# A change to a kernel

A Trainium2 kernel in raw Bass. Each change is traced through the code before it is run; then its result is given, and at the end why.

## The inputs

From the reference program:

~~~python
D_MODEL = 1024
BATCH = 1
SEQ = 2048
DEPTH = 1
POOL_WINDOWS = (2, 4, 8, 16)
POOL_GROUP = D_MODEL // 16
D_A = POOL_GROUP * len(POOL_WINDOWS)
N_HEADS = 8
HEAD_DIM = 64
D_B = N_HEADS * HEAD_DIM
Q_BLOCK = 128
SSM_GROUP = 16
D_C = D_MODEL // 4
SSM_GROUPS = D_C // SSM_GROUP
SSM_STATE = 64
DT_MIN = 0.001
DT_MAX = 0.1
DEEPNORM_ALPHA = (2.0 * DEPTH) ** 0.25
DEEPNORM_BETA = (8.0 * DEPTH) ** -0.25
LN_EPS = 1e-5
N_BRANCHES = 3
IN_SIZES = (D_A, D_A,
            D_B, D_B, D_B,
            N_HEADS,
            D_B,
            D_C, D_C,
            N_BRANCHES * D_MODEL)
IN_SPLITS = tuple(int(v) for v in np.cumsum(IN_SIZES)[:-1])
D_IN = int(sum(IN_SIZES))
F_OFFSET = D_A * 2 + D_B * 3
kernel_name = "hybrid_pool_fox_s5_gated_deepnorm"
~~~

The reference program's inputs, by name, type and shape:

~~~text
x: float32 [1, 2048, 1024]
w_in: float32 [1, 1024, 6152]
b_in: float32 [1, 6152]
pool_w: float32 [1, 4, 64, 64]
pool_scale: float32 [1, 256]
ssm_a_re: float32 [1, 16, 64]
ssm_a_im: float32 [1, 16, 64]
ssm_log_dt: float32 [1, 16]
ssm_b_re: float32 [1, 16, 64, 16]
ssm_b_im: float32 [1, 16, 64, 16]
ssm_c_re: float32 [1, 16, 16, 64]
ssm_c_im: float32 [1, 16, 16, 64]
ssm_d: float32 [1, 256]
w_glu: float32 [1, 256, 256]
b_glu: float32 [1, 256]
w_up_a: float32 [1, 256, 1024]
w_up_b: float32 [1, 512, 1024]
w_up_c: float32 [1, 256, 1024]
w_out: float32 [1, 1024, 1024]
ln_g: float32 [1, 1024]
ln_b: float32 [1, 1024]
~~~

## The kernel

This version passes the check below. Parts that the changes do not touch are left out, as marked.

~~~python
from contextlib import ExitStack
import numpy as np
import concourse.bass as bass
from concourse import mybir
F32 = mybir.dt.float32
F32R = mybir.dt.float32r
BF16 = mybir.dt.bfloat16
ACT = mybir.ActivationFunctionType
ALU = mybir.AluOpType
AX_X = mybir.AxisListType.X
P = 128
D = 1024
S = 2048
KT = D // P
HALF = S // 2
BANK = 512
NCH = HALF // BANK
WINDOWS = (2, 4, 8, 16)
HEADS = 8
HD = 64
D_B = HEADS * HD
D_C = D // 4
GROUPS, GC = 16, 16
# ... lines 24 to 37 left out
BLOCK, YG = 2 * P, 4
KEPT_BYTES = 4 * 2 * (16 + S // 2)
# ... lines 40 to 44 left out
class Kept:
    def __init__(self, nc, ctx, early_at):
        homes = [nc.sbuf_base + i * KEPT_BYTES for i in range(5)]
        homes.append(homes[4] + 8 * HALF)
        ctx.enter_context(nc.sbuf_tensor("kept", [P, KEPT_BYTES + 2 * HALF + 3 * BANK], F32))
        def at(name, home, shape, dt=F32, skip=0):
            return nc.alloc_sbuf_tensor_at(name, shape, dt, offset=homes[home] + skip)
        def sem(name):
            return ctx.enter_context(nc.semaphore(name))
# ... lines 54 to 57 left out
        self.k_ll = at("k_ll", 0, [P, S], F32R)
        self.q_st = at("q_st", 1, [P, S], F32R)
        self.f_row = at("f_row", 2, [P, S])
        self.vT = at("vT", 3, [HD, S])
        self.q_tmp = at("q_tmp", 3, [P, S], F32R)
# ... lines 63 to 66 left out
        self.zout = [at(f"zout{i}", 4, [P, HALF], skip=4 * i * HALF) for i in range(2)]
        self.s_sb0 = at("s_sb0", 4, [P, S])
        self.x_t = [at(f"x_t{m}", 4, [P, D], skip=4 * m * D) for m in range(2)]
# ... lines 70 to 76 stand in the diff
        self.wu_hi = nc.alloc_sbuf_tensor_at("wu_hi", [P, KT, KT, P], F32R, offset=self.wu_at)
        self.early_raw = nc.alloc_sbuf_tensor_at("early_raw", [P, EARLY, KT, P], F32, offset=early_at)
        self.early_lo = [nc.alloc_sbuf_tensor_at(f"wu_lo{i}", [P, KT, P], F32R, offset=early_at + i * KT * P * 4)
                         for i in range(EARLY)]
        self.kq_loaded, self.v_loaded, self.row_loaded = sem("kq_loaded"), sem("v_loaded"), sem("row_loaded")
        self.mix_loaded = [sem(f"mix_loaded{g}") for g in range(YG)]
        self.prod, self.y_high, self.y_split = sem("prod"), sem("y_high"), sem("y_split")
# ... lines 84 to 90 stand in the diff
            return ctx.enter_context(nc.sbuf_tensor(name, shape, dt))
        def sem(name):
            return ctx.enter_context(nc.semaphore(name))
        wf_raw = sb("wf_raw", [P, KT, HEADS])
        wf_st = sb("wf_st", [P, KT, P], F32R)
# ... lines 96 to 101 left out
        pool_w = sb("pool_w", [P, 2, P])
# ... lines 103 to 116 left out
        toep = sb("toep", [P, GROUPS, P])
        kern = xw[0:GC, :, 0:P]
        fcum = m_in[0:HEADS].rearrange("p g c -> p (g c)")
# ... lines 120 to 132 left out
        one = sb("one", [HEADS, 1])
        tile_ps = [ctx.enter_context(nc.psum_tensor(f"tile_ps{i}", [P, HALF], F32)) for i in range(2)]
# ... lines 135 to 150 stand in the diff
        for hf in range(2):
            first = (("pool", 4), ("in_table", 4), ("kern", 4), ("v", 4))
# ... lines 153 to 165 left out
        def _(sp):
            def load_w(row, n):
                sp.dma_start(w_raw[n % 2][:], row).then_inc(w_loaded[n % 2], 16)
# ... lines 169 to 188 stand in the diff
                    sp.dma_start(bias[:], io["b_tiles"][:, 0:T_HALF]).then_inc(f_loaded, 16)
                    for dst, src in SMALL:
                        sp.dma_start(dst, src).then_inc(consts, 16)
# ... lines 192 to 210 left out
                with sp.Fori(0, T_QKV // 2 - 1) as i:
                    for u in range(2):
                        sp.wait_ge(tile_done, i * 2 + (n0 + T_QKV0 + u + 1))
                        load_w(w_rows[bass.ds(i * (2 * P) + (T_QKV0 + u + 2) * P, P)], u)
                        store(scr["qkvT"][bass.ds(i * (2 * P) + u * P, P)], hf, u, i * 2 + (n0 + T_QKV0 + u))
# ... lines 216 to 222 stand in the diff
                    store(scr["qkvT"][(T_QKV - 2 + u) * P:(T_QKV - 1 + u) * P], hf, u, n)
        @block.scalar
        def _(act):
# ... lines 226 to 247 stand in the diff
                if hf == 0:
                    act.wait_ge(consts, n_consts)
                    act.activation(dt[:], dt[:], ACT.Exp).then_inc(disc_act, 1)
                    act.wait_ge(disc_arg, 1)
# ... lines 252 to 274 left out
                for j in range(2):
                    act.wait_ge(yT_in, 2 * (2 * hf + j + 1))
# ... lines 277 to 283 stand in the diff
                    act.activation(glu_v[:, e, :], glu_v[:, e, :], ACT.Sigmoid).then_inc(glu_sig, 1)
# ... lines 285 to 287 left out
        def _(dve):
            step = [0]
            def link(ins):
                step[0] += 1
                ins.then_inc(dve_step, 1)
                dve.wait_ge(dve_step, step[0])
            def split_w(par, n):
# ... lines 295 to 303 stand in the diff
                n = uses[name, hf] + i
                dve.wait_ge(aux_full, n + 1)
# ... lines 306 to 373 left out
            def state_inputs(hf):
# ... lines 375 to 385 left out
                dve.wait_ge(aux_free, uses["v", hf] + 4)
                dve.nop().then_inc(v_ready, 1)
            dve.memset(one[:], 1.0)
# ... lines 389 to 396 stand in the diff
                                      ALU.subtract).then_inc(f_split, 1)
# ... lines 398 to 513 left out
                for i in range(4):
# ... lines 515 to 517 left out
                    dve.wait_ge(yT_in, 4 * hf + i + 1)
# ... lines 519 to 527 stand in the diff
                    tile_from_end(2)
# ... lines 529 to 532 left out
        def _(pe):
            def open_bank(name, hf, i):
                n = uses[name, hf] + i
# ... lines 536 to 546 stand in the diff
                                             x[:, k, c * BANK:(c + 1) * BANK], start=(k == 0 and j == 0),
                                             stop=(k == KT - 1 and j == 2))
                last.then_inc(tile_done, 1)
# ... lines 550 to 572 left out
            def state_inputs(hf):
# ... lines 574 to 576 left out
                for i in range(4):
# ... lines 578 to 580 left out
                                         start=True, stop=True)
# ... lines 582 to 591 stand in the diff
                for i in range(T_ZA):
                    pe.wait_ge(tile_out, n0 + i + 1)
# ... lines 594 to 672 left out
        def _(pool):
# ... lines 674 to 754 left out
            def store_pooled(now, hf):
                pool.wait_ge(aux_free, uses["pool", hf] + 4)
                for i in range(2):
                    store_mix(i * P, now, pool_u[i][:, 16:], pool_stored)
# ... lines 759 to 768 stand in the diff
            for hf in range(2):
                now = slice(hf * HALF, (hf + 1) * HALF)
# ... lines 771 to 777 stand in the diff
                if hf == 0:
# ... lines 779 to 810 left out
def fill_plan():
# ... lines 812 to 815 left out
    counts = {s: FILL_BETWEEN for s in steps}
# ... lines 817 to 819 left out
    for t in range(Q_TILES):
# ... lines 821 to 826 stand in the diff
        before, done = done, done + counts[s]
# ... lines 828 to 833 left out
    return counts, ends, splits
Q_TILES = S // P
# ... lines 836 to 842 stand in the diff
    fill_counts, fill_ends, w_splits = fill_plan()
    with ExitStack() as ctx:
        def sb(name, shape, dt=F32):
            return ctx.enter_context(nc.sbuf_tensor(name, shape, dt))
        def sem(name):
            return ctx.enter_context(nc.semaphore(name))
        g_bias = sb("g_bias", [P, T_GATE])
        g_out, y_out = kept.g_out, kept.y_out
        k_hh = sb("k_hh", [P, S], F32R)
        k_ll, q_st, q_tmp, vT, f_row = kept.k_ll, kept.q_st, kept.q_tmp, kept.vT, kept.f_row
        v_st = sb("v_st", [P, Q_TILES, 2 * HD], F32R)
# ... lines 854 to 856 left out
        row_sum = sb("row_sum", [P, Q_TILES])
# ... lines 858 to 880 stand in the diff
            keys = (t + 1) * P
            return [(n0 + j, j * BANK, min(BANK, keys - j * BANK)) for j in range(-(-keys // BANK))]
        def splits(slot, last):
            return [j for j in w_splits[slot] if not (last and j == G_TILES)]
# ... lines 885 to 890 left out
        def _(sp):
            w_rows = io["w_tiles"].rearrange("m p (k c) -> (m p) k c", c=P)
            def load_w(first_row, par):
                sp.dma_start(gw_raw[par][:], w_rows[bass.ds(first_row, P)]).then_inc(gw_loaded[par], 16)
# ... lines 895 to 903 left out
            for phase in range(2):
# ... lines 905 to 916 left out
                for u in range(2):
# ... lines 918 to 925 left out
                    if phase == 1 and u == 0:
                        sp.wait_ge(s_full, HEADS * S_PIECES)
                        sp.wait_ge(y_stored, 16 * (HEADS * 8 - 7))
                        for g in range(YG):
                            for dst, src in ((kept.mix[g], scr["mixT"]), (kept.sil[g], scr["silT"])):
                                rows = src[g * (D // YG):(g + 1) * (D // YG)].rearrange("(k p) t -> p k t", p=P)
                                sp.dma_start(dst[:], rows[:, :, 0:BLOCK]).then_inc(kept.mix_loaded[g], 16)
                        sp.wait_ge(g_stored[0], 16 * (T_GATE + 2 * KT + 2))
                        sp.dma_start(kept.gate0[:], gates[0][:, :, 0:BLOCK]).then_inc(kept.gate0_loaded, 16)
# ... lines 935 to 943 stand in the diff
                for half in (slice(0, HD), slice(HD, P)):
                    pool.dma_start(k_ll[half].bitcast(F32), scr["qkvT"][bass.ds(q_row + D_B, HD)]).then_inc(kq_loaded, 16)
                    pool.dma_start(q_st[half].bitcast(F32), scr["qkvT"][bass.ds(q_row, HD)]).then_inc(kq_loaded, 16)
            def load_v(q_row):
                pool.dma_start(vT[:], scr["qkvT"][bass.ds(q_row + 2 * D_B, HD)]).then_inc(v_loaded, 16)
# ... lines 949 to 971 stand in the diff
        def phases(eng, before, body):
# ... lines 973 to 978 left out
        def _(act):
            def split_w(at, j):
                act.wait_ge(gw_loaded[j % 2], at(G_TILES * 8, 16 * (j // 2 + 1)))
                act.activation(gw_hi[j % 2][:], gw_raw[j % 2][:], ACT.Copy).then_inc(gw_split_hi, 1)
            def gates(at, in_phase, slot, last=False):
                for j in splits(slot, last):
                    split_w(at, j)
                for piece in fill_ends[slot]:
# ... lines 987 to 1003 stand in the diff
                    act.sem_inc(gw_split_hi, 1)
                    act.wait_ge(gb_loaded, 16)
                    act.activation(g_bias[:], g_bias[:], ACT.Copy, scale=0.5).then_inc(gb_half, 1)
                    act.wait_ge(gb_half, 1)
                else:
                    act.wait_ge(g_done, NCH * T_GATE)
                    for c in range(NCH):
                        for k in range(KT):
                            cols = slice(c * BANK, (c + 1) * BANK)
                            act.wait_ge(x2_loaded[c][k // 2], 16)
                            act.activation(x_hi[:, k, cols], x_raw[:, k, cols], ACT.Copy).then_inc(x2_hi, 1)
            def body(at, in_phase, last):
# ... lines 1016 to 1020 left out
                for t in range(Q_TILES):
                    act.wait_ge(max_ready, at(Q_TILES, t + 1))
                    row = s_sb[t % 2][:, 0:(t + 1) * P]
                    act.activation(row, row, ACT.Exp, bias=neg_max[t % 2][:],
# ... lines 1025 to 1031 stand in the diff
                        act.wait_ge(t_full, at(PT_USES, n + 3))
                        act.activation(pt_hi[:, k0 // P:(k0 + keys) // P, (t % 2) * P:(t % 2 + 1) * P],
# ... lines 1034 to 1048 stand in the diff
        @block.vector
        def _(dve):
            def split_w(at, j):
                dve.wait_ge(gw_split_hi, at(G_TILES, j + 1))
                dve.tensor_tensor(gw_lo[j % 2][:], gw_raw[j % 2][:], gw_hi[j % 2][:].bitcast(F32),
                                  ALU.subtract).then_inc(gw_split, 1)
            def logits(at, t):
                for j, (n, k0, keys) in enumerate(pieces(t)):
# ... lines 1057 to 1086 stand in the diff
                else:
                    for c in range(NCH):
                        for k in range(KT):
                            cols = slice(c * BANK, (c + 1) * BANK)
# ... lines 1091 to 1093 left out
            def body(at, in_phase, last):
# ... lines 1095 to 1101 left out
                dve.wait_ge(f_loaded, at(16, 16))
                logits(at, 0)
# ... lines 1104 to 1113 stand in the diff
                    for n, k0, keys in pieces(t):
                        dve.wait_ge(t_hi, at(PT_USES, n + 3))
# ... lines 1116 to 1123 stand in the diff
                        dve.tensor_tensor(kept.early_lo[i][:], kept.early_raw[:, i],
                                          kept.wu_hi[:, KT - 1 - i].bitcast(F32), ALU.subtract).then_inc(kept.wu_split, 1)
# ... lines 1126 to 1131 stand in the diff
            phases(dve, before, body)
        @block.tensor
        def _(pe):
# ... lines 1135 to 1146 left out
            def turn(at, t, fill):
                pe.wait_ge(p_ready, at(Q_TILES, t + 1))
                for j, (n, k0, keys) in enumerate(pieces(t)):
# ... lines 1150 to 1152 left out
                    for a in range(keys // P):
                        last = pe.transpose(t_ps[n % 2][:, a * P:(a + 1) * P],
                                            s_sb[t % 2][:, k0 + a * P:k0 + (a + 1) * P], ident[:])
# ... lines 1156 to 1174 stand in the diff
                    def fill(slot):
                        for _ in range(fill_counts[slot]):
# ... lines 1177 to 1191 left out
                            if r == 3 * KT - 1:
# ... lines 1193 to 1204 stand in the diff
                            last = pe.transpose(t_ps[b][:, t * HD:(t + 1) * HD], vT[:, k * P:(k + 1) * P],
                                                ident[0:HD, 0:HD])
                        last.then_inc(t_full, 1)
# ... lines 1208 to 1242 left out
def stage_merge(nc, io, scr, kept, out):
    with ExitStack() as ctx:
        def sb(name, shape, dt=F32):
            return ctx.enter_context(nc.sbuf_tensor(name, shape, dt))
        def sem(name):
            return ctx.enter_context(nc.semaphore(name))
# ... lines 1249 to 1266 left out
        wo_loaded = [sem(f"wo_loaded{i}") for i in range(KT // 2)]
        gate_loaded = [kept.gate0_loaded, *(sem(f"gate_loaded{i}") for i in range(1, RING))]
        mix_loaded, prod, y_high, y_split = kept.mix_loaded, kept.prod, kept.y_high, kept.y_split
# ... lines 1270 to 1279 stand in the diff
            body(0, True, False)
            with eng.Fori(1, BLOCKS - 1) as b:
# ... lines 1282 to 1366 left out
        def _(dve):
# ... lines 1368 to 1384 left out
            def moments(b, m):
                n = m + 1
                dve.wait_ge(h_sum, b * 2 + n)
                for c in range(2):
# ... lines 1389 to 1395 stand in the diff
                dve.tensor_scalar(var, var, EPS, None, ALU.add).then_inc(h_var, 1)
# ... lines 1397 to 1511 left out
            def load_x(b, m):
                pool.dma_start(x_t[m][:], io["x_tok"][bass.ds(b * BLOCK + m * P, P)]).then_inc(xt_loaded[m], 16)
# ... lines 1514 to 1536 left out
def prelude(nc, ident, ident_b, mask):
    with nc.semaphore("made") as made, nc.Block() as block:
        @block.gpsimd
        def _(pool):
# ... lines 1541 to 1544 left out
            for m in (ident, ident_b):
                pool.affine_select(out=m[:], in_=m[:], compare_op=ALU.not_equal, fill=1.0, base=0,
# ... lines 1547 to 1553 stand in the diff
        ident = ctx.enter_context(nc.sbuf_tensor("ident", [P, P], F32))
        mask = ctx.enter_context(nc.sbuf_tensor("mask", [P, P], BF16))
# ... lines 1556 to 1559 left out
        kept = Kept(nc, ctx, early_at)
        with ExitStack() as x_ctx:
            x_hi = x_ctx.enter_context(nc.sbuf_tensor("x_hi", [P, KT, HALF], F32R))
# ... lines 1563 to 1574 left out
    cols = np.concatenate([zc, za, ga, gb, gc, q, k, v, zg])
# ... lines 1576 to 1604 left out
    io = {n: nc.dram_tensor(f"in_{n}", a.shape, F32, kind="ExternalInput").ap() for n, a in arrays.items()}
# ... lines 1606 to 1609 left out
~~~

## The check

Each version is built for the chip and then run in the instruction-level simulator with its race detector on. The run must end, and the outputs must be finite and agree with the reference within bounds. A version can fail by a data race, a semaphore race, a deadlock, NaN or inf, wrong values, a read of memory that it has not written, or a refusal by the build. The simulator fills memory that was never written with NaN and refuses most reads of bytes that still belong to an earlier tile. The race detector takes semaphore waits and drains, with what follows from them, as order. Queue order serves between TensorE's matmuls and transposes, except in the row-tile case below; on another engine it does not order a compute instruction's write after an earlier compute instruction's read, whatever the distance. It also counts as data races, when nothing orders them, two engines on one PSUM bank and 32-partition quadrant, reads included; two matmuls from different row tiles of one tiling mode into one bank and quadrant; and two Pool instructions in which different Q7 cores both read or both write the same 16 partitions, the cores being counted from each operand's start partition. A wait on an engine's compute instruction covers its earlier compute instructions. Most reads of SBUF or PSUM bytes last written under another tensor's name are refused, padding included.

## Change 1, to the kernel above

~~~diff
--- before.py
+++ after.py
@@ -70,7 +70,7 @@
         self.sig = at("sig", 5, [P, HALF])
         self.bx, self.by = (at(n, 5, [P, GROUPS, GC], skip=4 * (HALF + i * GROUPS * GC)) for i, n in enumerate(("bx", "by")))
         self.g_out = [at(f"g_out{i}", 5, [P, BANK], skip=4 * i * BANK) for i in range(NCH)]
-        self.y_out = [at(f"y_out{i}", 5, [HD, 2 * P], skip=4 * (2 * BANK + i * 2 * P)) for i in range(2)]
+        self.y_out = [at(f"y_out{i}", 5, [P, 2 * P], skip=4 * (2 * BANK + i * 2 * P)) for i in range(2)]
         self.ln_g = at("ln_g", 5, [P, D])
         self.gate0 = nc.alloc_sbuf_tensor_at("gate0", [P, 3, BLOCK], F32, offset=early_at - 12 * BLOCK)
         self.wu_at = early_at - 12 * BLOCK - 4 * KT * KT * P
@@ -84,7 +84,7 @@
         self.wu_high, self.wu_split = sem("wu_high"), sem("wu_split")
         self.z_stored = [sem(f"z_stored{i}") for i in range(2)]
         self.g_stored = [sem(f"g_stored{i}") for i in range(NCH)]
-        self.last_y_stored, self.gate0_loaded = sem("last_y_stored"), sem("gate_loaded0")
+        self.last_y_stored, self.gate0_loaded, self.passed = sem("last_y_stored"), sem("gate_loaded0"), sem("passed")
 def stage_project(nc, io, scr, kept, ident, x_hi, x_lo, x_raw, w_hi, w_lo, w_raw):
     with ExitStack() as ctx:
         def sb(name, shape, dt=F32):
@@ -135,16 +135,18 @@
         aux_ps = [ctx.enter_context(nc.psum_tensor(f"aux_ps{i}", [P, BANK], F32)) for i in range(4)]
         x_loaded = [sem(f"x_loaded{k}") for k in range(KT)]
         w_loaded = [sem(f"w_loaded{i}") for i in range(2)]
+        first_hi, first_split = sem("first_hi"), sem("first_split")
+        x_late = [sem(f"x_late{k}") for k in range(KT // 2)]
         z_stored = kept.z_stored
-        (x_split_hi, x_split, w_split_hi, w_split, f_loaded, f_zero, f_split_hi, f_split, f_low, consts, pool_w_zero, pool_w_in,
+        (x_split_hi, x_split, w_split_hi, w_split, f_loaded, zeroed, f_split_hi, f_split, f_low, consts, pool_w_in,
          tile_done, tile_out, sig_ready, aux_full, aux_free, pool_stored, glu_stored, dve_step, pool_step, x_used,
-         disc_act, disc_arg, coefs, in_table, out_table, kern_ready, toep_zero, toep_set,
+         disc_act, disc_arg, coefs, in_table, out_table, kern_ready, toep_set,
          pooled, v_ready, zc_out, zc_stored, u_loaded, scanned, glu_in, glu_sig, glu_out, yT_in, gelu_done, f_arg, f_exp, f_ln,
          f_done, f_stored) = (
             sem(n) for n in (
-                "x_split_hi", "x_split", "w_split_hi", "w_split", "f_loaded", "f_zero", "f_split_hi", "f_split", "f_low", "consts",
-                "pool_w_zero", "pool_w_in", "tile_done", "tile_out", "sig_ready", "aux_full", "aux_free",
-                "pool_stored", "glu_stored", "dve_step", "pool_step", "x_used", "disc_act", "disc_arg", "coefs", "in_table", "out_table", "kern_ready", "toep_zero", "toep_set", "pooled",
+                "x_split_hi", "x_split", "w_split_hi", "w_split", "f_loaded", "zeroed", "f_split_hi", "f_split", "f_low", "consts",
+                "pool_w_in", "tile_done", "tile_out", "sig_ready", "aux_full", "aux_free",
+                "pool_stored", "glu_stored", "dve_step", "pool_step", "x_used", "disc_act", "disc_arg", "coefs", "in_table", "out_table", "kern_ready", "toep_set", "pooled",
                 "v_ready", "zc_out", "zc_stored", "u_loaded", "scanned", "glu_in", "glu_sig", "glu_out", "yT_in", "gelu_done", "f_arg",
                 "f_exp", "f_ln", "f_done", "f_stored"))
         uses, at = {}, 0
@@ -169,20 +171,24 @@
             def store(dst, hf, u, n):
                 sp.wait_ge(tile_out, n + 1)
                 sp.dma_start(dst[:, hf * HALF:(hf + 1) * HALF], zout[u][:]).then_inc(z_stored[u], 16)
-            def load_x(hf):
+            def load_x():
                 for k in range(KT):
-                    if hf == 1:
-                        sp.wait_ge(x_used, k + 1)
-                    sp.dma_start(x_raw[:, k, :],
-                                 io["xT"][k * P:(k + 1) * P, hf * HALF:(hf + 1) * HALF]).then_inc(x_loaded[k], 16)
+                    sp.wait_ge(x_used, k + 1)
+                    sp.dma_start(x_raw[:, k, :], io["xT"][k * P:(k + 1) * P, HALF:]).then_inc(x_loaded[k], 16)
             w_rows = io["w_tiles"].rearrange("m p (k c) -> (m p) k c", c=P)
             def row(i):
                 return w_rows[i * P:(i + 1) * P]
+            def load_first():
+                load_w(row(0), 0)
+                for k in range(KT):
+                    sp.dma_start(x_raw[:, k, 0:BANK], io["xT"][k * P:(k + 1) * P, 0:BANK]).then_inc(x_loaded[k], 16)
+                for k in range(0, KT, 2):
+                    rows = io["xT"][k * P:(k + 2) * P].rearrange("(k p) t -> p k t", p=P)
+                    sp.dma_start(x_raw[:, k:k + 2, BANK:HALF], rows[:, :, BANK:HALF]).then_inc(x_late[k // 2], 16)
             for hf in range(2):
                 n0 = hf * T_HALF
                 if hf == 0:
-                    load_w(row(0), 0)
-                    load_x(0)
+                    load_first()
                     load_w(row(1), 1)
                     sp.dma_start(wf_raw[:], io["w_f"]).then_inc(f_loaded, 16)
                     sp.dma_start(f_bias[:], io["b_f"]).then_inc(f_loaded, 16)
@@ -216,7 +222,7 @@
                 for u in range(2):
                     n = n0 + T_HALF - 2 + u
                     if hf == 0 and u == 1:
-                        load_x(1)
+                        load_x()
                     if hf == 0 or u == 0:
                         sp.wait_ge(tile_done, n + 1)
                         load_w(row(u + hf * T_HALF), n + 2)
@@ -226,22 +232,33 @@
             def split_w(par, loaded):
                 act.wait_ge(w_loaded[par], loaded)
                 act.activation(w_hi[par][:], w_raw[par][:], ACT.Copy).then_inc(w_split_hi, 1)
-            def split_x(hf, ks):
+            def split_first():
+                w_half = slice(0, KT // 2)
+                act.wait_ge(w_loaded[0], 16)
+                act.activation(w_hi[0][:, w_half], w_raw[0][:, w_half], ACT.Copy).then_inc(first_hi, 1)
+                for c in range(NCH):
+                    for k in range(KT):
+                        cols = slice(c * BANK, (c + 1) * BANK)
+                        act.wait_ge(x_late[k // 2] if c else x_loaded[k], 16)
+                        act.activation(x_hi[:, k, cols], x_raw[:, k, cols], ACT.Copy).then_inc(x_split_hi, 1)
+                        if c == 0 and k == 1:
+                            w_half = slice(KT // 2, KT)
+                            act.activation(w_hi[0][:, w_half], w_raw[0][:, w_half], ACT.Copy).then_inc(w_split_hi, 1)
+            def split_x(ks):
                 for k in ks:
-                    act.wait_ge(x_loaded[k], 16 * (hf + 1))
-                    if hf == 1 and k < KT - 1:
+                    act.wait_ge(x_loaded[k], 32)
+                    if k < KT - 1:
                         act.wait_ge(x_used, KT + k + 1)
-                    elif hf == 1:
+                    else:
                         act.wait_ge(tile_done, T_HALF)
                     act.activation(x_hi[:, k, :], x_raw[:, k, :], ACT.Copy).then_inc(x_split_hi, 1)
             for hf in range(2):
                 n0 = hf * T_HALF
                 if hf == 0:
-                    split_w(0, 16)
-                    split_x(0, range(KT))
+                    split_first()
                     split_w(1, 16)
                     act.wait_ge(f_loaded, 48)
-                    act.wait_ge(f_zero, 1)
+                    act.wait_ge(zeroed, 1)
                     act.activation(wf_st[:, :, 0:HEADS], wf_raw[:], ACT.Copy).then_inc(f_split_hi, 1)
                 for i in range(2):
                     split_w(i, 8 * n0 + 32)
@@ -277,7 +294,7 @@
                     act.activation(yT[:, j, :], yT[:, j, :], ACT.Gelu_apprx_tanh).then_inc(gelu_done, 1)
                 if hf == 0:
                     split_w(0, 8 * T_HALF + 16)
-                    split_x(1, range(KT))
+                    split_x(range(KT))
                     split_w(1, 8 * T_HALF + 16)
                 for e in range(2):
                     act.wait_ge(glu_in, 2 * (2 * hf + e + 1))
@@ -295,9 +312,25 @@
                 dve.wait_ge(w_split_hi, n + 1)
                 dve.tensor_tensor(w_lo[par][:], w_raw[par][:], w_hi[par][:].bitcast(F32),
                                   ALU.subtract).then_inc(w_split, 1)
-            def split_x(hf, ks):
+            def split_first():
+                w_half = slice(0, KT // 2)
+                dve.wait_ge(first_hi, 1)
+                dve.tensor_tensor(w_lo[0][:, w_half], w_raw[0][:, w_half], w_hi[0][:, w_half].bitcast(F32),
+                                  ALU.subtract).then_inc(first_split, 1)
+                for c in range(NCH):
+                    for k in range(KT):
+                        cols = slice(c * BANK, (c + 1) * BANK)
+                        dve.wait_ge(x_split_hi, c * KT + k + 1)
+                        dve.tensor_tensor(x_lo[:, k, cols], x_raw[:, k, cols], x_hi[:, k, cols].bitcast(F32),
+                                          ALU.subtract).then_inc(x_split, 1)
+                        if c == 0 and k == 1:
+                            w_half = slice(KT // 2, KT)
+                            dve.wait_ge(w_split_hi, 1)
+                            dve.tensor_tensor(w_lo[0][:, w_half], w_raw[0][:, w_half], w_hi[0][:, w_half].bitcast(F32),
+                                              ALU.subtract).then_inc(w_split, 1)
+            def split_x(ks):
                 for k in ks:
-                    dve.wait_ge(x_split_hi, hf * KT + k + 1)
+                    dve.wait_ge(x_split_hi, NCH * KT + k + 1)
                     dve.tensor_tensor(x_lo[:, k, :], x_raw[:, k, :], x_hi[:, k, :].bitcast(F32),
                                       ALU.subtract).then_inc(x_split, 1)
             def bank(name, hf, i):
@@ -389,8 +422,7 @@
             for hf in range(2):
                 n0 = hf * T_HALF
                 if hf == 0:
-                    split_w(0, 0)
-                    split_x(0, range(KT))
+                    split_first()
                     split_w(1, 1)
                     dve.wait_ge(f_split_hi, 1)
                     dve.tensor_tensor(wf_st[:, :, F_LOW:F_LOW + HEADS], wf_raw[:], wf_st[:, :, 0:HEADS].bitcast(F32),
@@ -519,9 +551,9 @@
                     dve.nop().then_inc(aux_free, 1)
                 next_split(2 + hf)
                 if hf == 0:
-                    split_x(1, range(1))
+                    split_x(range(1))
                     tile_from_end(1)
-                    split_x(1, range(1, KT))
+                    split_x(range(1, KT))
                     next_split(1)
                     glu_combine()
                 else:
@@ -536,11 +568,24 @@
                 if n >= 4:
                     pe.wait_ge(aux_free, n - 3)
                 return aux_ps[n % 4]
-            def project(par, n, hf=None):
+            def project_first():
+                for c in range(NCH):
+                    for k in range(KT):
+                        cols = slice(c * BANK, (c + 1) * BANK)
+                        if c == 0 and k == 0:
+                            pe.wait_ge(first_split, 1)
+                        if c == 0 and k == KT // 2:
+                            pe.wait_ge(w_split, 1)
+                        pe.wait_ge(x_split, c * KT + k + 1)
+                        for j, (w, x) in enumerate(((w_hi, x_hi), (w_lo, x_hi), (w_hi, x_lo))):
+                            last = pe.matmul(tile_ps[0][:, cols], w[0][:, k, :], x[:, k, cols], start=(k == 0 and j == 0),
+                                             stop=(k == KT - 1 and j == 2))
+                last.then_inc(tile_done, 1)
+            def project(par, n, new_x=False):
                 pe.wait_ge(w_split, n + 1)
                 for k in range(KT):
-                    if hf is not None:
-                        pe.wait_ge(x_split, hf * KT + k + 1)
+                    if new_x:
+                        pe.wait_ge(x_split, NCH * KT + k + 1)
                     for j, (w, x) in enumerate(((w_hi, x_hi), (w_lo, x_hi), (w_hi, x_lo))):
                         for c in range(NCH):
                             last = pe.matmul(tile_ps[par][:, c * BANK:(c + 1) * BANK], w[par][:, k, :],
@@ -582,10 +627,11 @@
                     last.then_inc(aux_full, 1)
             for hf in range(2):
                 n0 = hf * T_HALF
-                if hf == 1:
+                if hf == 0:
+                    project_first()
+                else:
                     pe.wait_ge(tile_out, n0 - 1)
-                project(0, n0, hf)
-                if hf == 1:
+                    project(0, n0, True)
                     pe.wait_ge(tile_out, n0)
                 project(1, n0 + 1)
                 forget_logits(hf)
@@ -759,10 +805,10 @@
             for rows, c, v in ((slice(0, 64), 0, -1.0), (slice(64, P), 0, 1.0), (slice(0, 64), 1, 1.0),
                                (slice(64, P), 1, -1.0)):
                 link(pool.memset(sgn[rows, c:c + 1], v))
-            pool.memset(wf_st[:].bitcast(F32), 0.0).then_inc(f_zero, 1)
-            pool.memset(toep[:], 0.0).then_inc(toep_zero, 1)
-            pool.memset(pool_w[:], 0.0).then_inc(pool_w_zero, 1)
-            pool.wait_ge(pool_w_zero, 1)
+            pool.memset(wf_st[:].bitcast(F32), 0.0).then_inc(zeroed, 1)
+            pool.memset(toep[:], 0.0).then_inc(zeroed, 1)
+            pool.memset(pool_w[:], 0.0).then_inc(zeroed, 1)
+            pool.wait_ge(zeroed, 3)
             for w in range(4):
                 a = 64 * (w % 2)
                 pool.dma_start(pool_w[a:a + 64, w // 2, a:a + 64], io["pool_w"][w]).then_inc(pool_w_in, 16)
@@ -771,7 +817,7 @@
                 if hf == 0:
                     tables()
                     pool.wait_ge(kern_ready, 1)
-                    pool.wait_ge(toep_zero, 1)
+                    pool.wait_ge(zeroed, 2)
                     for s in range(TAU):
                         pool.dma_start(toep[GC * s:GC * (s + 1), :, GC * s:P],
                                        kern[:, :, 0:P - GC * s]).then_inc(toep_set, 16)
@@ -821,6 +867,8 @@
         counts[t, 0] = rest * (t + 1) // Q_TILES - rest * t // Q_TILES
     for t, more in enumerate(FILL_SHORT):
         counts[t, 0] += more
+    counts[Q_TILES - 2, 0] -= FILL_LAST
+    counts[Q_TILES - 1, 0] += FILL_LAST
     ends, splits, done = {s: [] for s in slots}, {s: [] for s in slots}, 0
     splits["start"].append(1)
     for n, s in enumerate(slots):
@@ -836,7 +884,7 @@
 PHASE_HEADS = HEADS // 2
 G_TILES = T_GATE // PHASE_HEADS
 FILL_SHORT = (9, 6)
-FILL_START, FILL_END, FILL_TAIL, FILL_BETWEEN = 30, 16, 22, 3
+FILL_START, FILL_END, FILL_TAIL, FILL_BETWEEN, FILL_LAST = 30, 16, 22, 3, 3
 S_PIECES = sum(-(-(t + 1) // 4) for t in range(Q_TILES))
 PT_USES = 2 + S_PIECES
 def stage_attend(nc, io, scr, kept, ident, ident_b, mask, x_hi, x_lo, x_raw, gw_hi, gw_lo, gw_raw):
@@ -858,23 +906,24 @@
         row_inv = sb("row_inv", [P, Q_TILES])
         pt_hi = sb("pt_hi", [P, Q_TILES, 2 * P], F32R)
         pt_lo = sb("pt_lo", [P, Q_TILES, 2 * P], F32R)
-        o_low = sb("o_low", [HD, 2 * P])
+        o_low = sb("o_low", [P, 2 * P])
         s_ps = [ctx.enter_context(nc.psum_tensor(f"s_ps{i}", [P, BANK], F32)) for i in range(3)]
         t_ps = [ctx.enter_context(nc.psum_tensor(f"t_ps{i}", [P, BANK], F32)) for i in range(2)]
-        o_ps = ctx.enter_context(nc.psum_tensor("o_ps", [P, 2, 2 * P], F32))
+        o_ps = ctx.enter_context(nc.psum_tensor("o_ps", [P, 2 * P], F32))
         g_ps = [ctx.enter_context(nc.psum_tensor(f"g_ps{i}", [P, BANK], F32)) for i in range(NCH)]
         gw_loaded = [sem(f"gw_loaded{i}") for i in range(2)]
-        passed = [sem(f"passed{i}") for i in range(3)]
+        passed = kept.passed
         g_stored, last_y_stored = kept.g_stored, kept.last_y_stored
         y_stored, y_free = sem("y_stored"), sem("y_free")
         x2_loaded = [[sem(f"x2_loaded{c}_{k}") for k in range(0, KT, 2)] for c in range(NCH)]
         x_lo_used, early_loaded = sem("x_lo_used"), sem("early_loaded")
-        (x2_hi, x2_split, gb_loaded, gb_half, gw_split_hi, gw_split, g_done, g_ready, k_hi,
-         k_lo, q_hi_tmp, q_hi, q_lo, s_full, s_free, max_ready, p_ready, t_full, t_hi, t_lo, inv_ready, o_full,
-         o_low_ready, o_sum, y_ready) = (
+        (x2_hi, x2_split, gb_loaded, gb_half, gw_split_hi, gw_split, g_done, g_ready, kq_high,
+         kq_low, s_full, s_free, max_ready, p_ready, t_full, t_hi, t_lo, inv_ready, o_full,
+         o_low_ready, o_sum, y_ready, inv_stored, inv_loaded) = (
             sem(n) for n in (
-                "x2_hi", "x2_split", "gb_loaded", "gb_half", "gw_split_hi", "gw_split", "g_done", "g_ready", "k_hi", "k_lo", "q_hi_tmp", "q_hi", "q_lo", "s_full", "s_free", "max_ready",
-                "p_ready", "t_full", "t_hi", "t_lo", "inv_ready", "o_full", "o_low_ready", "o_sum", "y_ready"))
+                "x2_hi", "x2_split", "gb_loaded", "gb_half", "gw_split_hi", "gw_split", "g_done", "g_ready", "kq_high", "kq_low", "s_full", "s_free", "max_ready",
+                "p_ready", "t_full", "t_hi", "t_lo", "inv_ready", "o_full", "o_low_ready", "o_sum", "y_ready", "inv_stored",
+                "inv_loaded"))
         kq_loaded, v_loaded, f_loaded = kept.kq_loaded, kept.v_loaded, kept.row_loaded
         def pieces(t):
             n0 = sum(-(-(a + 1) // 4) for a in range(t))
@@ -935,9 +984,9 @@
                     if phase == 0:
                         sp.wait_ge(g_done, (m0 + T_GATE - 1 + u) * 2)
                         load_w((T_HALF + u) * P, u)
-            sp.wait_ge(y_ready, HEADS * 8)
+            sp.wait_ge(y_ready, HEADS * 8 + 1)
             row = (HEADS - 1) * HD + 2 * P
-            sp.dma_start(scr["mixT"][row:row + HD, 14 * P:], y_out[1][:]).then_inc(last_y_stored, 16)
+            sp.dma_start(scr["mixT"][row:row + HD, 14 * P:], y_out[1][0:HD]).then_inc(last_y_stored, 16)
         @block.gpsimd
         def _(pool):
             def load_kq(q_row):
@@ -949,23 +998,24 @@
             def load_f(h):
                 pool.dma_start(f_row[:], scr["fcum"][bass.ds(h, 1)].partition_broadcast(P)).then_inc(f_loaded, 16)
             def store_y(h8, row, p):
-                pool.wait_ge(y_ready, h8 + (p + 1))
+                pool.wait_ge(y_ready, h8 + (p + 2))
                 pool.dma_start(scr["mixT"][bass.ds(row, HD), p * 2 * P:(p + 1) * 2 * P],
-                               y_out[p % 2][:]).then_inc(y_stored, 16)
+                               y_out[p % 2][0:HD]).then_inc(y_stored, 16)
                 pool.wait_ge(y_stored, h8 * 16 + 16 * (p + 1))
                 pool.sem_inc(y_free, 1)
             pool.sem_inc(y_free, 2)
             for u in range(2):
                 pool.wait_ge(kept.z_stored[u], 8 * 2 * (T_SIL + T_QKV))
             with pool.Fori(0, HEADS - 1) as h:
-                for p in range(6):
+                for p in range(5):
                     store_y(h * 8, h * HD + 2 * P, p)
                 pool.wait_ge(s_full, h * S_PIECES + S_PIECES)
                 load_kq(h * HD + HD)
-                store_y(h * 8, h * HD + 2 * P, 6)
+                store_y(h * 8, h * HD + 2 * P, 5)
                 load_v(h * HD + HD)
                 pool.wait_ge(s_free, h * S_PIECES + S_PIECES)
                 load_f(h + 1)
+                store_y(h * 8, h * HD + 2 * P, 6)
                 store_y(h * 8, h * HD + 2 * P, 7)
             for p in range(7):
                 store_y((HEADS - 1) * 8, (HEADS - 1) * HD + 2 * P, p)
@@ -987,17 +1037,31 @@
                     j, c = divmod(piece, NCH)
                     act.wait_ge(g_done, at(G_TILES * NCH, piece + 1))
                     act.wait_ge(g_stored[c], at(G_TILES * 16, 16 * (j + 1)))
-                    act.sem_inc(passed[0])
+                    act.sem_inc(passed)
                     act.activation(g_out[c][:], g_ps[c][:], ACT.Tanh, scale=0.5,
                                    bias=g_bias[:, bass.ds(in_phase(G_TILES, j), 1)]).then_inc(g_ready, 1)
             def low_rows(at, p):
                 act.wait_ge(o_full, at(8, p + 1))
-                act.activation(o_low[:], o_ps[HD:P, 0, :], ACT.Copy).then_inc(o_low_ready, 1)
-            def split_kq(loaded):
+                act.activation(o_low[0:HD], o_ps[HD:P, :], ACT.Copy).then_inc(o_low_ready, 1)
+            def factors_out(at, p):
+                act.wait_ge(inv_ready, at(8, p + 1))
+                act.dma_start(scr["inv"][bass.ds(at(8, p), 1)].rearrange("o (q a) -> q (o a)", a=2),
+                              row_inv[:, 2 * p:2 * p + 2]).then_inc(inv_stored, 16)
+            def factors_in(at, p):
+                if p >= 2:
+                    act.wait_ge(y_ready, at(8, p))
+                else:
+                    act.wait_ge(y_ready, at(8, 1))
+                act.wait_ge(inv_stored, at(128, 16 * (p + 1)))
+                act.dma_start(y_out[p % 2][HD:P], scr["inv"][bass.ds(at(8, p), 1)].partition_broadcast(HD)
+                              ).then_inc(inv_loaded, 16)
+            def split_kq(loaded, between=None):
                 act.wait_ge(kq_loaded, loaded)
-                act.activation(k_hh[:], k_ll[:].bitcast(F32), ACT.Copy).then_inc(k_hi, 1)
-                act.activation(q_tmp[HD:P], q_st[HD:P].bitcast(F32), ACT.Copy, scale=HD ** -0.5).then_inc(q_hi_tmp, 1)
-                act.activation(q_st[0:HD], q_st[0:HD].bitcast(F32), ACT.Copy, scale=HD ** -0.5).then_inc(q_hi, 1)
+                act.activation(k_hh[:], k_ll[:].bitcast(F32), ACT.Copy).then_inc(kq_high, 1)
+                if between:
+                    between()
+                act.activation(q_tmp[HD:P], q_st[HD:P].bitcast(F32), ACT.Copy, scale=HD ** -0.5).then_inc(kq_high, 1)
+                act.activation(q_st[0:HD], q_st[0:HD].bitcast(F32), ACT.Copy, scale=HD ** -0.5).then_inc(kq_high, 1)
             def before(phase):
                 if phase == 0:
                     split_kq(64)
@@ -1025,7 +1089,10 @@
                                    accum_out=row_sum[:, t:t + 1]).then_inc(p_ready, 1)
                     gates(at, in_phase, (t, 0), last)
                     if t % 2 == 0 and t >= 2:
+                        factors_out(at, t // 2 - 1)
                         low_rows(at, t // 2 - 1)
+                    if t % 2 == 1 and t >= 3:
+                        factors_in(at, t // 2 - 1)
                     for j, (n, k0, keys) in enumerate(pieces(t)):
                         if j:
                             gates(at, in_phase, (t, j), last)
@@ -1034,15 +1101,17 @@
                                        t_ps[n % 2][:, 0:keys].rearrange("p (k q) -> p k q", q=P),
                                        ACT.Copy).then_inc(t_hi, 1)
                 gates(at, in_phase, "end", last)
+                factors_out(at, 7)
                 if last:
                     act.wait_ge(early_loaded, 16 * EARLY)
                     for i in range(EARLY_SPLIT):
                         act.activation(kept.wu_hi[:, KT - 1 - i], kept.early_raw[:, i], ACT.Copy).then_inc(kept.wu_high, 1)
+                    factors_in(at, 7)
                     for g in range(YG):
                         act.wait_ge(kept.prod, g + 1)
                         act.activation(group(kept.y_hi, g), kept.mix[g][:], ACT.Copy).then_inc(kept.y_high, 1)
                 else:
-                    split_kq(at(64, 128))
+                    split_kq(at(64, 128), lambda: factors_in(at, 7))
                 low_rows(at, 7)
                 gates(at, in_phase, "tail", last)
             phases(act, before, body)
@@ -1057,30 +1126,38 @@
                     dve.wait_ge(s_full, at(S_PIECES, n + 1))
                     if t >= 2 and j == 0:
                         dve.wait_ge(t_full, at(PT_USES, pieces_to(t - 2) + 2))
-                    dve.sem_inc(passed[1])
+                    dve.sem_inc(passed)
                     dve.tensor_tensor_reduce(s_sb[t % 2][:, k0:k0 + keys], s_ps[n % 3][:, 0:keys],
                                              f_row[:, k0:k0 + keys], 1.0, -3e38, ALU.subtract, ALU.max,
                                              mx[t % 2][:, j:j + 1]).then_inc(s_free, 1)
                 dve.wait_ge(s_free, at(S_PIECES, pieces_to(t)))
                 dve.tensor_reduce(neg_max[t % 2][:], mx[t % 2][:, 0:len(pieces(t))], AX_X, ALU.max,
                                   negate=True).then_inc(max_ready, 1)
+            def add_rows(at, p):
+                dve.wait_ge(o_low_ready, at(8, p + 1))
+                dve.wait_ge(y_ready, at(8, p + 1))
+                dve.sem_inc(passed)
+                dve.tensor_tensor(o_low[HD:P], o_ps[0:HD, :], o_low[0:HD], ALU.add).then_inc(o_sum, 1)
             def output(at, p):
-                dve.wait_ge(o_low_ready, at(8, p + 1))
+                dve.wait_ge(o_sum, at(8, p + 2))
+                dve.wait_ge(inv_loaded, at(128, 16 * (p + 1)))
                 dve.wait_ge(y_free, at(8, p + 1))
                 y = y_out[p % 2]
-                dve.tensor_tensor(y[:], o_ps[0:HD, 0, :], o_low[:], ALU.add).then_inc(o_sum, 1)
-                dve.wait_ge(o_sum, at(8, p + 1))
-                dve.tensor_tensor(y[:], y[:], o_ps[0:HD, 1, :], ALU.mult).then_inc(y_ready, 1)
+                dve.tensor_tensor(y[0:HD].rearrange("d (a q) -> d a q", a=2),
+                                  o_low[HD:P].rearrange("d (a q) -> d a q", a=2),
+                                  y[HD:P].rearrange("d (q a) -> d a q", a=2), ALU.mult).then_inc(y_ready, 1)
             def split_kq(n):
-                dve.wait_ge(k_hi, n)
+                dve.wait_ge(kq_high, 3 * n - 2)
                 dve.tensor_tensor(k_ll[:], k_ll[:].bitcast(F32), k_hh[:].bitcast(F32),
-                                  ALU.subtract).then_inc(k_lo, 1)
-                dve.wait_ge(q_hi_tmp, n)
+                                  ALU.subtract).then_inc(kq_low, 1)
+                dve.wait_ge(kq_high, 3 * n - 1)
                 dve.scalar_tensor_tensor(q_st[HD:P], q_st[HD:P].bitcast(F32), HD ** -0.5, q_tmp[HD:P].bitcast(F32),
-                                         ALU.mult, ALU.subtract).then_inc(q_lo, 1)
+                                         ALU.mult, ALU.subtract).then_inc(kq_low, 1)
             def before(phase):
                 if phase == 0:
                     dve.sem_inc(gw_split, 1)
+                    dve.sem_inc(o_sum, 1)
+                    dve.sem_inc(y_ready, 1)
                     split_kq(1)
                     for u in range(2):
                         dve.wait_ge(kept.z_stored[u], 8 * 2 * (T_SIL + T_QKV))
@@ -1104,10 +1181,10 @@
                 for t in range(Q_TILES):
                     if t + 1 < Q_TILES:
                         logits(at, t + 1)
-                    for j in splits((t, 0), last):
-                        split_w(at, j)
                     if t % 2 == 0 and t >= 2:
-                        output(at, t // 2 - 1)
+                        if t >= 4:
+                            output(at, t // 2 - 2)
+                        add_rows(at, t // 2 - 1)
                     if t % 2 == 1:
                         dve.wait_ge(p_ready, at(Q_TILES, t + 1))
                         dve.reciprocal(row_inv[:, t - 1:t + 1], row_sum[:, t - 1:t + 1]).then_inc(inv_ready, 1)
@@ -1116,8 +1193,11 @@
                         part = (slice(None), slice(k0 // P, (k0 + keys) // P), slice((t % 2) * P, (t % 2 + 1) * P))
                         dve.tensor_tensor(pt_lo[part], t_ps[n % 2][:, 0:keys].rearrange("p (k q) -> p k q", q=P),
                                           pt_hi[part].bitcast(F32), ALU.subtract).then_inc(t_lo, 1)
+                    for j in splits((t, 0), last):
+                        split_w(at, j)
                 for j in splits("end", last):
                     split_w(at, j)
+                output(at, 6)
                 if last:
                     for i in range(EARLY_SPLIT):
                         dve.wait_ge(kept.wu_high, i + 1)
@@ -1126,6 +1206,7 @@
                     split_y(dve, kept, 0)
                 else:
                     split_kq(at(1, 2))
+                add_rows(at, 7)
                 output(at, 7)
                 for j in splits("tail", last):
                     split_w(at, j)
@@ -1156,19 +1237,13 @@
                     last.then_inc(t_full, 1)
             def values(at, p):
                 pe.wait_ge(t_lo, at(PT_USES, pieces_to(2 * p + 1) + 2))
-                if p:
-                    pe.wait_ge(y_ready, at(8, p))
+                pe.wait_ge(o_sum, at(8, p + 1))
                 last_key = 2 * p + 1
                 for k in range(last_key + 1):
                     q = slice(P, 2 * P) if k == last_key else slice(0, 2 * P)
                     for j, pt in enumerate((pt_hi, pt_lo)):
-                        pe.matmul(o_ps[:, 0, q], v_st[:, k, :], pt[:, k, q], start=(k == 0 and j == 0),
-                                  stop=(k == last_key and j == 1))
-                pe.wait_ge(inv_ready, at(8, p + 1))
-                pe.sem_inc(passed[2])
-                for a in range(2):
-                    last = pe.transpose(o_ps[0:HD, 1, a * P:(a + 1) * P],
-                                        row_inv[:, 2 * p + a:2 * p + a + 1].broadcast_to([P, HD]), ident[:])
+                        last = pe.matmul(o_ps[:, q], v_st[:, k, :], pt[:, k, q], start=(k == 0 and j == 0),
+                                         stop=(k == last_key and j == 1))
                 last.then_inc(o_full, 1)
             def head(at, phase):
                     filled = [0]
@@ -1193,12 +1268,11 @@
                                 mm.then_inc(g_done, 1)
                     if phase == 0:
                         fill("start")
-                    pe.wait_ge(k_lo, at(1, 1))
-                    pe.wait_ge(q_hi, at(1, 1))
-                    pe.wait_ge(q_lo, at(1, 1))
+                    pe.wait_ge(kq_high, at(3, 3))
+                    pe.wait_ge(kq_low, at(2, 2))
                     queries(at, 0)
                     pe.wait_ge(v_loaded, at(16, 16))
-                    pe.sem_inc(passed[2])
+                    pe.sem_inc(passed)
                     for b in range(2):
                         for t in range(8):
                             k = 8 * b + t
@@ -1270,10 +1344,10 @@
         wu_high, wu_split = kept.wu_high, kept.wu_split
         xt_loaded = [sem(f"xt_loaded{m}") for m in range(2)]
         out_stored = [sem(f"out_stored{m}") for m in range(2)]
-        (ln_loaded, passed, wo_high, wo_split, lifted, weighted, part_sum, merged,
+        (ln_loaded, wo_high, wo_split, lifted, weighted, part_sum, merged,
          m_high, m_split, h_full, h_sum, h_stats, h_mean, h_var, h_root, h_rstd, h_norm, h_scaled, h_out, h_part, tail, last_stored) = (
             sem(n) for n in (
-                "ln_loaded", "passed", "wo_high", "wo_split", "lifted",
+                "ln_loaded", "wo_high", "wo_split", "lifted",
                 "weighted", "part_sum", "merged", "m_high", "m_split", "h_full", "h_sum", "h_stats", "h_mean",
                 "h_var", "h_root", "h_rstd", "h_norm", "h_scaled", "h_out", "h_part", "tail", "last_stored"))
         def blocks(eng, body):
@@ -1389,7 +1463,7 @@
                     last = dve.bn_stats(stats[m][:, c, :], x_t[m][:, c * BANK:(c + 1) * BANK])
                 last.then_inc(h_stats, 1)
                 dve.wait_ge(h_stats, b * 2 + n)
-                dve.sem_inc(passed)
+                dve.sem_inc(kept.passed)
                 dve.bn_aggr(mean_var[m][:], stats[m][:]).then_inc(h_mean, 1)
                 dve.wait_ge(h_mean, b * 2 + n)
                 var = mean_var[m][:, 1:2]
@@ -1547,7 +1621,8 @@
                                    pattern=[[-1, P]], channel_multiplier=1)
             pool.affine_select(out=mask[:], in_=mask[:], compare_op=ALU.is_ge, fill=-1e30, base=0,
                                pattern=[[-1, P]], channel_multiplier=1)
-SCRATCH = {"zcT": (D_C, S), "mixT": (D, S), "silT": (D, S), "qkvT": (3 * D_B, S), "gateT": (3 * D, S), "fcum": (HEADS, S)}
+SCRATCH = {"zcT": (D_C, S), "mixT": (D, S), "silT": (D, S), "qkvT": (3 * D_B, S), "gateT": (3 * D, S), "fcum": (HEADS, S),
+           "inv": (HEADS * (Q_TILES // 2), 2 * P)}
 def hybrid_trunk(nc, io, out, stages=3):
     scr = {n: nc.dram_tensor(n, shape, F32, kind="Internal").ap() for n, shape in SCRATCH.items()}
     with ExitStack() as ctx:
~~~

### Trace

1. Inventory, in diff order.
- `y_out` grows from HD to P partitions at home 5; `passed` becomes one semaphore in `Kept`.
- Project: new `first_hi`, `first_split` and four `x_late`; three zero semaphores merge into `zeroed`.
- SP: `load_first` loads bank 0 of x by k, then the rest by pairs; `load_x` serves the second half only.
- ACT and DVE: `split_first` and a reduced `split_x`. PE: `project_first` and `project(..., new_x)`.
- Pool: memsets count on `zeroed`.
- `fill_plan` moves FILL_LAST = 3 matmuls of work from tile 14 to 15.
- Attend: `o_low` takes P partitions, `o_ps` shrinks to [P, 256], `kq_high`/`kq_low` replace five semaphores, `inv_stored`/`inv_loaded` are new.
- SP and Pool store `y_out[..][0:HD]`; `y_ready` has an offset of 1; stores 5 and 6 move.
- ACT: `factors_out`, `factors_in`, `between`. DVE: `add_rows` and a later `output`. PE: the transposes of `row_inv` go.
- Merge uses `kept.passed`; SCRATCH gets `inv` [64, 256].

2. First tile of project. ACT converts w k 0..3 (`first_hi` 1), then x c=0 k=0, k=1, then w k 4..7 (`w_split_hi` 1). DVE follows in the same order. PE waits `first_split` 1 at k=0, `w_split` 1 at k=4 and `x_split` c*8+k+1. At k=4 both weight halves exist. Counts: `x_split` ends at NCH*KT = 16, and the next half waits 16+k+1. `split_w(1, 1)` waits `w_split_hi` 2, its true number. Each bank opens with its own start at k=0, j=0. No gap here.

3. x loads. `x_loaded[k]` gets 16 at first and 32 after the second-half load, matching `act.wait_ge(x_loaded[k], 32)`. `x_late[k // 2]` gets one DMA of 16 for two k. Each has one DMA in flight, and the SP waits `x_used` before the reload. The lines that raise `x_used` are left out.

4. `zeroed`: three Pool memsets, waits 1 (ACT, `wf_st`), 2 (`toep`), 3 (`pool_w`). All increments are by one engine in the order of the waits, and a wait covers the earlier instructions. Closed.

5. `kq_high`: ACT adds k, q_tmp, q per head, so 3n-2 and 3n-1 name k and q_tmp; PE waits at(3, 3). `kq_low` gets two per head, PE waits at(2, 2). These agree. `passed` has no printed wait. Semaphore total: +4 in project, +1 kept, -4 attend, -1 merge, so no growth overall.

6. Factor layout. `factors_out` puts `row_inv[q, 2p+a]` at element 2q+a of the row. `output` reads `y[HD:P]` as "(q a) -> a q" against `o_low[HD:P]` as "(a q)". Column a*128+q meets its own factor. Both SBUF inputs start at partition 64; `add_rows` has one PSUM input and one SBUF input. Legal operands.

7. `o_ps` and `o_low`. `values(p)` waits `o_sum` p+1 with one initial increment, so `add_rows(p-1)` has read the bank. `low_rows(p)` follows `o_full`, hence also that read. `add_rows(p)` waits `o_low_ready`, so ACT and DVE do not meet on the bank, and `y_ready` p+1, so `output(p-1)` has read the upper half of `o_low`. Ordered.

8. `y_ready` and `y_free`. Store p waits p+2, the count after `output(p)`. `output(6)` needs `y_free` 7 = 2+5, stores 0..4, all before `load_kq`. `output(7)` needs store 5, which now comes before `load_v`; it waits for `output(5)`, in DVE iteration 14, behind Pool's wait for the head's `s_full`. No cycle.

9. `inv_stored`: is one DMA in flight at a time? Out(0) is at t=2, in(0) at t=3 waits 16; out(1) at t=4, in(1) at t=5 waits 32; out(6) at 14, in(6) at 15; out(7) and in(7) after. ACT waits for each before issuing the next. That also protects `row_inv` from the next head's reciprocal. Closed.

10. `inv_loaded`: the same question. The increments come from `factors_in(p)` at t=2p+3; the only wait is DVE's `dve.wait_ge(inv_loaded, at(128, 16 * (p + 1)))` in `output(p)`, at iteration 2p+4. ACT never waits on it. What orders load 1 after load 0 has landed? Head 0: load 0 is issued at t=3, load 1 at t=5. In between ACT waits `y_ready` at(8, 1) = 1, which DVE's initial `sem_inc` already gives, and `inv_stored` 32, which speaks of another DMA.

11. Indirect paths for load 1. `output(0)` is in DVE iteration 4, after `logits(5)`. ACT's exp of t=5 needs only `max_ready` 6 from that `logits(5)`. ACT's pieces of t=4 are two; with two `t_ps` banks, reuse needs the subtraction two uses back, at most tile 3's, from iteration 3. (The exact PE wait line is left out.) `low_rows(1)` needs `values(1)`, which needs `add_rows(0)` from iteration 2. None includes `output(0)`, so load 1 can be issued while `output(0)` still waits for 16.

12. Other trips. For p=4, load p comes after tile 10 with three pieces; its third piece needs the bank of its first, hence DVE iteration 10, which comes after `output(3)`. There the order exists indirectly. At the end it is missing again: load 6 is issued at t=15, then `factors_in(7)` waits `y_ready` at(8, 7), that is `output(5)`, and `inv_stored` 128. `output(6)` comes after DVE's whole tile loop and "end" splits. `kq_loaded` in between needs Pool's stores 0..4 and its wait for `s_full`, not `output(6)`. Loads 6 and 7 can thus both be in flight while `output(6)` waits for 112. This gap does not depend on the hidden `t_ps` wait.

13. Does the ACT queue give the order? The Trainium skill's page on DMA says completion is not FIFO per issuing engine, and that two DMAs in flight on one semaphore let the later one's increments fill the earlier one's count. So wait 16 in `output(0)` or 112 in `output(6)` can be met with the increments of the next load, with factors not yet landed in `y[HD:P]`.

14. Remaining places. The upper half of `y_out` shares buffer p%2 with load p-2, whose reader is covered by `y_ready` at(8, p); for p 0 and 1, at(8, 1) covers the previous head. `load_v` writes partitions 0..63, while `q_tmp` is used in HD:P. Merge changes only `passed`.

15. Weighing. The arithmetic, layouts and counts hold, and no deadlock is seen. The one fault is the shared `inv_loaded` with two broadcasts in flight, first possible at loads 0 and 1 of head 0 and again at loads 6 and 7 of each head. A detector that goes by order should report a wait that different increments can meet; the dependent unordered read of `y[HD:P]` is the secondary form. The forecast is a semaphore race.

Verdict before the run: it fails with a semaphore race (chance of passing: 12 in 100).

### Result

The version passed the check. It also gave the right result on a Trainium2 chip.

## Why change 1 passed

A near version failed with a data race:

~~~text
PsumBankConflict: PSUM bank conflict (core 0): DVE READ(o_ps) and the earlier PE WRITE(o_ps) both use PSUM bank 5, partitions 0-31, and nothing orders them: the earlier instruction is PE instruction #2698 and engine DVE is only synchronized with PE instructions through #2682.
Prior Instruction I-7124 :  PE Matmult out=[dt.float32@o_ps_set+384:[[512, 128], [1, 128]]] in=[dt.float32r@pt_lo_set+896:[[4096, 128], [1, 128]], dt.float32r@v_st_set+384:[[2048, 128], [1, 128]]] start_tensor_calc=False stop_tensor_calc=True tile_size=(128, 128) tile_position=(0, 0)  update:S[o_full]++1
[cut]
~~~

From that version to this one (the hunks that bear on the fault; 4 others are left out):

~~~diff
--- before.py
+++ after.py
@@ -910,5 +910,5 @@
         s_ps = [ctx.enter_context(nc.psum_tensor(f"s_ps{i}", [P, BANK], F32)) for i in range(3)]
         t_ps = [ctx.enter_context(nc.psum_tensor(f"t_ps{i}", [P, BANK], F32)) for i in range(2)]
-        o_ps = ctx.enter_context(nc.psum_tensor("o_ps", [P, 2, 2 * P], F32))
+        o_ps = ctx.enter_context(nc.psum_tensor("o_ps", [P, 2 * P], F32))
         g_ps = [ctx.enter_context(nc.psum_tensor(f"g_ps{i}", [P, BANK], F32)) for i in range(NCH)]
         gw_loaded = [sem(f"gw_loaded{i}") for i in range(2)]
@@ -1043,7 +1043,5 @@
             def low_rows(at, p):
                 act.wait_ge(o_full, at(8, p + 1))
-                act.wait_ge(o_sum, at(8, p + 2))
-                act.sem_inc(passed)
-                act.activation(o_low[0:HD], o_ps[HD:P, p % 2, :], ACT.Copy).then_inc(o_low_ready, 1)
+                act.activation(o_low[0:HD], o_ps[HD:P, :], ACT.Copy).then_inc(o_low_ready, 1)
             def factors_out(at, p):
                 act.wait_ge(inv_ready, at(8, p + 1))
@@ -1133,10 +1134,11 @@
                 dve.tensor_reduce(neg_max[t % 2][:], mx[t % 2][:, 0:len(pieces(t))], AX_X, ALU.max,
                                   negate=True).then_inc(max_ready, 1)
+            def add_rows(at, p):
+                dve.wait_ge(o_low_ready, at(8, p + 1))
+                dve.wait_ge(y_ready, at(8, p + 1))
+                dve.sem_inc(passed)
+                dve.tensor_tensor(o_low[HD:P], o_ps[0:HD, :], o_low[0:HD], ALU.add).then_inc(o_sum, 1)
             def output(at, p):
-                dve.wait_ge(o_low_ready, at(8, p + 1))
-                dve.wait_ge(y_ready, at(8, p + 2))
-                dve.sem_inc(passed)
-                dve.tensor_tensor(o_low[HD:P], o_ps[0:HD, p % 2, :], o_low[0:HD], ALU.add).then_inc(o_sum, 1)
-                dve.wait_ge(o_sum, at(8, p + 3))
+                dve.wait_ge(o_sum, at(8, p + 2))
                 dve.wait_ge(inv_loaded, at(128, 16 * (p + 1)))
                 dve.wait_ge(y_free, at(8, p + 1))
@@ -1155,6 +1157,6 @@
                 if phase == 0:
                     dve.sem_inc(gw_split, 1)
-                    dve.sem_inc(o_sum, 2)
-                    dve.sem_inc(y_ready, 2)
+                    dve.sem_inc(o_sum, 1)
+                    dve.sem_inc(y_ready, 1)
                     split_kq(1)
                     for u in range(2):
@@ -1180,6 +1182,8 @@
                     if t + 1 < Q_TILES:
                         logits(at, t + 1)
-                    if t % 2 == 0 and t >= 4:
-                        output(at, t // 2 - 2)
+                    if t % 2 == 0 and t >= 2:
+                        if t >= 4:
+                            output(at, t // 2 - 2)
+                        add_rows(at, t // 2 - 1)
                     if t % 2 == 1:
                         dve.wait_ge(p_ready, at(Q_TILES, t + 1))
@@ -1203,4 +1207,5 @@
                 else:
                     split_kq(at(1, 2))
+                add_rows(at, 7)
                 output(at, 7)
                 for j in splits("tail", last):
@@ -1238,5 +1243,5 @@
                     q = slice(P, 2 * P) if k == last_key else slice(0, 2 * P)
                     for j, pt in enumerate((pt_hi, pt_lo)):
-                        last = pe.matmul(o_ps[:, p % 2, q], v_st[:, k, :], pt[:, k, q], start=(k == 0 and j == 0),
+                        last = pe.matmul(o_ps[:, q], v_st[:, k, :], pt[:, k, q], start=(k == 0 and j == 0),
                                          stop=(k == last_key and j == 1))
                 last.then_inc(o_full, 1)
~~~

The place most likely to break is the reuse of `o_ps`. `values(p)` waits `pe.wait_ge(o_sum, at(8, p + 1))`. With one initial increment, that count is met only after `add_rows(p - 1)` has read `o_ps[0:HD, :]`. `add_rows` itself waits `o_low_ready`, so ACT's read comes earlier too.

In the near version `o_ps` was `[P, 2, 2 * P]`, which is 2 * 256 * 4 = 2048 bytes: both halves lay in one bank. `dve.sem_inc(o_sum, 2)` let `values(1)` pass its wait for 2 before any sum had been made.

The message names that matmul. `v_st_set+384` is k = 3, the last key of p = 1; `o_ps_set+384` is the second half of slot 1; and it updates `o_full`. The DVE read is likely the sum for p = 0 in slot 0: other bytes, same bank. The rule comes from the message and the PSUM page: two engines must be ordered per bank and quadrant, not per address. One slot with one initial credit prevents the overlap.

The factor loads hold as well. Between loads p and p + 1 on ACT stands `factors_out(p + 1)`, and its `inv_stored` count is awaited before load p + 1 is issued.

The trace in hindsight. Step 7 closed the real bank hazard correctly. Step 10 went wrong: it dismissed `act.wait_ge(inv_stored, at(128, 16 * (p + 1)))` as a wait that speaks "of another DMA"; steps 11, 12, 13 and 15 built on that.

The other DMA is `factors_out(p + 1)`, queued on ACT after load p. Its slowest dimension is 128 and the load's is 64, so both use 16 engines. The Trainium skill's DMA page says each engine's semaphore increment is a strongly ordered write, landing after every earlier write of that engine. All 16 increments of the store therefore imply that load p has landed, its own increments included.

Step 13 cited the warning that completion is not FIFO. That case is a later DMA on fewer engines than the earlier one, which is not this one. Step 12 is right that `output(6)` need not precede load 7, but load 6 has landed by then, so the wait for 112 cannot be met early. Which of these facts the detector uses is not shown.

To carry over. When two DMAs share a semaphore, check whether a DMA issued between them on the same queue is awaited in full before the second is issued, and whether it and the first both use all 16 engines. When a PSUM tensor is double-buffered, check that its slots lie in different banks before giving the writer a second credit.
